# A change to a kernel

A Trainium2 kernel in raw Bass. Each change is traced through the code before it is run; then its result is given, and at the end why.

## The inputs

From the reference program:

~~~python
D_MODEL = 2048
BATCH = 1
SEQ = 256
DEPTH = 1
HEAD_DIM = 128
N_FOX_HEADS = 8
N_MOBA_HEADS = 8
FOX_WIDTH = N_FOX_HEADS * HEAD_DIM
MOBA_WIDTH = N_MOBA_HEADS * HEAD_DIM
MIX_WIDTH = FOX_WIDTH + MOBA_WIDTH
FOX_Q_BLOCK = 128
MOBA_BLOCK = 256
MOBA_TOPK = 3
MOBA_Q_CHUNK = 32
REL_BUCKETS = 32
REL_MAX_DIST = 128
N_GROUPS = 4
EXPERTS_PER_GROUP = 4
N_EXPERTS = N_GROUPS * EXPERTS_PER_GROUP
EXPERT_TOPK = 2
D_EXPERT = 512
EPS = 1e-6
NEG = -1e30
kernel_name = 'hymba_fox_moba_hmoe_layer'
_drawn_inputs = setup_inputs
def setup_inputs(seed: int = 0) -> dict:
    key = jax.random.key(seed)
    ks = jax.random.split(key, 20)
    f32 = jnp.float32
    L = DEPTH
    nrm = jax.random.normal
    x = nrm(ks[0], (BATCH, SEQ, D_MODEL), f32)
    attn_norm_g = 1.0 + 0.02 * nrm(ks[1], (L, D_MODEL), f32)
    w_qkv = nrm(ks[2], (L, D_MODEL, 3 * MIX_WIDTH), f32) * D_MODEL ** -0.5
    w_fg = nrm(ks[3], (L, D_MODEL, N_FOX_HEADS), f32) * (0.1 * D_MODEL ** -0.5)
    w_in = jnp.concatenate([w_qkv, w_fg], axis=-1)
    b_forget = 4.0 + 0.5 * nrm(ks[4], (L, N_FOX_HEADS), f32)
    fox_out_norm_g = 1.0 + 0.02 * nrm(ks[5], (L, FOX_WIDTH), f32)
    moba_out_norm_g = 1.0 + 0.02 * nrm(ks[6], (L, MOBA_WIDTH), f32)
    rel_bias = 0.5 * nrm(ks[7], (N_MOBA_HEADS, REL_BUCKETS), f32)
    w_out = nrm(ks[8], (L, MIX_WIDTH, D_MODEL), f32) * MIX_WIDTH ** -0.5
    ffn_norm_g = 1.0 + 0.02 * nrm(ks[9], (L, D_MODEL), f32)
    w_group_router = nrm(ks[10], (L, D_MODEL, N_GROUPS), f32) * D_MODEL ** -0.5
    b_group_router = 0.01 * nrm(ks[11], (L, N_GROUPS), f32)
    w_expert_router = nrm(ks[12], (L, D_MODEL, N_GROUPS, EXPERTS_PER_GROUP), f32) * D_MODEL ** -0.5
    b_expert_router = 0.01 * nrm(ks[13], (L, N_GROUPS, EXPERTS_PER_GROUP), f32)
    w_gate = nrm(ks[14], (L, N_EXPERTS, D_MODEL, D_EXPERT), f32) * D_MODEL ** -0.5
    w_up = nrm(ks[15], (L, N_EXPERTS, D_MODEL, D_EXPERT), f32) * D_MODEL ** -0.5
    w_down = nrm(ks[16], (L, N_EXPERTS, D_EXPERT, D_MODEL), f32) * D_EXPERT ** -0.5
    final_norm_g = 1.0 + 0.02 * nrm(ks[17], (D_MODEL,), f32)
    return {'x': x, 'attn_norm_g': attn_norm_g, 'w_in': w_in, 'b_forget': b_forget,
            'fox_out_norm_g': fox_out_norm_g, 'moba_out_norm_g': moba_out_norm_g, 'rel_bias': rel_bias,
            'w_out': w_out, 'ffn_norm_g': ffn_norm_g, 'w_group_router': w_group_router,
            'b_group_router': b_group_router, 'w_expert_router': w_expert_router,
            'b_expert_router': b_expert_router, 'w_gate': w_gate, 'w_up': w_up, 'w_down': w_down,
            'final_norm_g': final_norm_g}
def setup_inputs(seed=0):
    import zlib
    import numpy as np
    out = dict(_drawn_inputs(seed))
    spreads = {}
    factors = {'fox_out_norm_g': 11.647,
     'moba_out_norm_g': 11.44,
     'b_group_router': 27.175,
     'b_expert_router': 62.211,
     'final_norm_g': 7.968,
     'ffn_norm_g': 8.0}
    for name, (base, spread) in spreads.items():
        noise = np.random.default_rng([zlib.crc32(name.encode()), seed]).standard_normal(out[name].shape)
        drawn = base * np.exp(spread * noise) if base else spread * noise
        out[name] = jnp.asarray(drawn.astype(out[name].dtype))
    for name, factor in factors.items():
        out[name] = (out[name] * factor).astype(out[name].dtype)
    return out
~~~

## The kernel

This version passes the check below. Parts that the changes do not touch are left out, as marked.

~~~python
from contextlib import ExitStack
import numpy as np
import concourse.bass as bass
from concourse import mybir
ALU = mybir.AluOpType
ACT = mybir.ActivationFunctionType
AX = mybir.AxisListType
F32 = mybir.dt.float32
F32R = mybir.dt.float32r
I32 = mybir.dt.int32
P = 128
T = 256
HALF = T // P
D = 2048
KD = D // P
HD = 128
HEADS = 16
FOX = 8
GROUP_H = 4
HEAD_GROUPS = HEADS // GROUP_H
NE = 16
F = 512
KF = F // P
CAP = 64
PAIRS = NE // 2
NG = 4
# ... lines 27 to 31 left out
SLOT = 2048
RING = 6
MOE_RING = 16
EARLY = 6
KPS = SLOT // 512
FREE = 1
SLOTS_QKV = 3 * KD // KPS
SLOTS_IN = HEAD_GROUPS * SLOTS_QKV
SLOTS_OUT = (D // 512) * KD // KPS
SLOTS_PAIR = 2 * (2 * KD // KPS + KF * D // SLOT)
SLOTS_PASS = PAIRS * SLOTS_PAIR
N_HALVES = 2 * (SLOTS_IN + SLOTS_OUT)
SPLITS = 4
HALF_SLOT = SLOT // 2
# ... lines 46 to 57 stand in the diff
    def put(name, a):
        a = np.asarray(a).reshape(len(a), -1)
        table[:a.shape[0], COLS[name].start:COLS[name].start + a.shape[1]] = a
    put("ident", np.eye(P))
# ... lines 62 to 67 stand in the diff
    gains = np.concatenate([i[n].reshape(-1) for n in ("attn_norm_g", "fox_out_norm_g", "moba_out_norm_g",
                                                       "ffn_norm_g")])
    put("gT", gains.reshape(3 * KD, P).T)
    put("wf", i["w_in"][0, :, 3 * D:].reshape(KD, P, FOX).transpose(1, 0, 2))
    routers = np.concatenate([i["w_group_router"][0], i["w_expert_router"][0].reshape(D, NE)], 1)
    put("wr", routers.reshape(KD, P, NG + NE).transpose(1, 0, 2))
    put("bf", np.tile(i["b_forget"], (P, HALF)))
    put("rb", np.tile(np.concatenate([i["b_group_router"].reshape(-1), i["b_expert_router"].reshape(-1)]), (P, HALF)))
# ... lines 76 to 90 left out
def layer(nc, x_in, xT_in, small_in, w_in, w_out, w_gate, w_up, w_down, g_final, out):
    ctx = ExitStack()
    with ctx:
        def sem(name):
            return ctx.enter_context(nc.semaphore(name))
        start, attention = ExitStack(), ExitStack()
        def sb(name, shape, dt=F32, until=ctx):
            return until.enter_context(nc.sbuf_tensor(name, shape, dt))
        sb("before_xT", [P, SPLITS * HALF_SLOT * 2 + KD * T], F32, start)
        xT = sb("xT", [P, KD, T], F32, start)
# ... lines 101 to 109 left out
        gfin = sb("gfin", [P, D])
        sg = sb("sg", [P, F])
        hid = sb("hid", [P, F])
        hidT = sb("hidT", [P, KF, P])
        pickD = sb("pickD", [P, HALF, 2 * CAP])
        pickW = sb("pickW", [P, HALF, 2 * CAP])
        y_sum = sb("y_sum", [P, HALF, D])
# ... lines 117 to 120 left out
        sc = sb("sc", [P, 384], F32, attention)
# ... lines 122 to 126 left out
        ring = sb("ring", [P, RING, SLOT])
        x = sb("x", [P, HALF, D])
        both = sb("heads_rows", [P, 4096])
        newT = both[:, :].rearrange("p (k t) -> p k t", k=KD)
# ... lines 131 to 138 left out
        small = sb("small", [P, C_N])
        def of(name, rows_=P):
            return small[0:rows_, COLS[name]]
        ident, tri, ones, strict = of("ident"), of("tri"), of("ones"), of("strict")
        tri_ones = small[:, COLS["tri"].start:COLS["ones"].stop]
        window, ramp, gT = of("window"), of("ramp"), of("gT")
        wf, wr = of("wf"), of("wr")
# ... lines 146 to 159 left out
        ssq = sb("ssq", [P, 24])
        ms = sb("ms", [P, 2])
        sd = sb("sd", [P, 2])
        r0 = sb("r0", [P, 2])
        r1 = sb("r1", [P, 2])
# ... lines 165 to 178 stand in the diff
        halves_used = sem("halves_used")
        moe_in = [sem(f"moe_in{s}") for s in range(MOE_RING)]
# ... lines 181 to 187 left out
        small_pe, small_dve, small_act = sem("small_pe"), sem("small_dve"), sem("small_act")
# ... lines 189 to 198 left out
        x_added = sem("x_added")
        xt_full = sem("xt_full")
# ... lines 201 to 207 stand in the diff
        y_zero = sem("y_zero")
        wt_full, wt_moved = sem("wt_full"), sem("wt_moved")
        gate_read, hid_ready = sem("gate_read"), sem("hid_ready")
        y_moved_act, y_moved_dve = sem("y_moved_act"), sem("y_moved_dve")
        out_ready, out_stored = sem("out_ready"), sem("out_stored")
# ... lines 213 to 215 left out
        w_in_v = w_in.rearrange("o (j k p) n -> (o p) j k n", p=P, k=KPS)
# ... lines 217 to 220 left out
        gT_cols = COLS["gT"].start
        OUT_ORDER = [(kind, cb, 2 * kind + j) for kind in range(2) for cb in range(4) for j in range(2)]
        GATHER_BANKS = (6, 7, 4, 5)
        LAST_BANKS = (0, 1, 6, 7)
        LAST_ORDER = (0, 2, 1, 3)
        XT_BANK = {0: 4, 1: 6, 2: 0, 3: 2}
        OUT_BANKS = {(0, 0): 0, (0, 1): 2, (0, 2): 0, (0, 3): 2, (1, 0): 4, (1, 1): 6, (1, 2): 0, (1, 3): 2}
        def moe_slot(j):
            s = j % MOE_RING
            if s < EARLY:
                return early_a[:, s, :] if s < 4 else early_b[:, s - 4, :]
            s -= EARLY
            return ring[:, (SLOTS_IN + SLOTS_OUT + s) % RING, :] if s < RING else extra[:, s - RING, :]
        def tokens_of(cols):
# ... lines 235 to 242 left out
        def half_block(n):
            s, part = divmod(n, 2)
            return s, s % RING, slice(part * HALF_SLOT, (part + 1) * HALF_SLOT)
        @block.sync
        def _(sp):
            def qkv_load(hg, s, first):
                b, j = divmod(s, KD // KPS)
                kind, half = divmod(hg, 2) if first else (hg // 2, hg % 2)
                col = kind * 3072 + half * 512 + b * 1024
                if not first or s >= RING:
                    sp.wait_ge(halves_split, 2 * (hg * SLOTS_QKV + s - RING + 1))
# ... lines 254 to 265 stand in the diff
                    for h in range(HALF):
                        sp.dma_start(x[:, h, :], x_in[0, h * P:(h + 1) * P, :]).then_inc(x_loaded, 16)
            with sp.Fori(1, HEAD_GROUPS) as hg:
                for s in range(SLOTS_QKV):
                    qkv_load(hg, s, False)
            def moe_load(j, pair, j_in_pair):
# ... lines 272 to 275 left out
                dst = moe_slot(j)
                if w is w_down_v:
                    src = src.rearrange("p o d -> p (o d)")
                else:
                    dst, src = dst.rearrange("p (k f) -> p k f", k=KPS), src.rearrange("p o k f -> p (o k) f")
# ... lines 281 to 313 left out
            for n in range(4):
                h, cols = n // 2, slice(n % 2 * (D // 2), (n % 2 + 1) * (D // 2))
                sp.wait_ge(out_ready, n + 1)
                sp.dma_start(out[0, h * P:(h + 1) * P, cols], x[:, h, cols]).then_inc(out_stored, 16)
            sp.wait_ge(out_stored, 16 * 4)
        @block.scalar
        def _(act):
            own = Own(act, act_step)
            for s in (exps_ready, gate_read, y_moved_act, t_moved):
                act.sem_inc(s, FREE)
            def root(k, cols=slice(0, 2)):
                act.wait_ge(ms_ready, k)
                nc.scalar.activation(sd[:, cols], ms[:, cols], ACT.Sqrt).then_inc(sd_ready, 1)
# ... lines 327 to 333 stand in the diff
            act.wait_ge(first_loaded, 16)
            for k in range(KD):
                if k % 4 == 0:
# ... lines 337 to 348 stand in the diff
                    act.wait_ge(t_full, FREE + 4 * g + a + 1)
                    act.wait_ge(pv_full, FREE + 4 * g + a)
                    nc.scalar.activation(prT[:, :], bank[7][:, 0:3 * P], ACT.Copy).then_inc(t_moved, 1)
                def exps(a):
                    act.wait_ge(nmx_ready, 4 * g + a + 1)
                    act.wait_ge(t_full, FREE + 4 * g + a)
# ... lines 355 to 372 left out
            def period(h, s, attending):
# ... lines 374 to 377 left out
                if s == SLOTS_QKV - 1:
                    act.wait_ge(halves_used, 2 * SLOTS_QKV * h + 2 * s + 2)
                    if attending:
                        act.wait_ge(pv_full, FREE + 4 * h)
                    for half in range(HALF):
                        nc.scalar.activation(v_tok[:, half, :], bank[4 + half][:, :], ACT.Copy,
                                             scale=rs[:, 0, half:half + 1]).then_inc(v_moved, 1)
            for s in range(SLOTS_QKV):
                if s == 4:
                    act.wait_ge(x_loaded, 16 * HALF)
                    for h in range(HALF):
                        nc.scalar.activation((heads, rows)[h][:, :], x[:, h, :], ACT.Square,
# ... lines 390 to 399 stand in the diff
                for s in range(SLOTS_QKV):
                    period(h, s, True)
            def new_x(cb):
                for h in range(HALF):
                    act.wait_ge(x_added, 2 * cb + h + 1)
                    act.wait_ge(squares, HALF + 2 * cb + h)
                    part = slice(cb * 512, (cb + 1) * 512)
                    nc.scalar.activation(sqs[:, :, :].rearrange("p o t -> p (o t)"), x[:, h, part], ACT.Square,
                                         accum_out=ssq[:, 2 + 4 * h + cb:3 + 4 * h + cb]).then_inc(squares, 1)
            def new_xT(cb):
                act.wait_ge(xt_full, 2 * cb + 1)
# ... lines 411 to 426 left out
                    new_x(i // 2 - 5)
            new_xT(2)
# ... lines 429 to 435 stand in the diff
            for h in range(HALF):
                nc.scalar.activation(y_sum[:, h, :], x[:, h, :], ACT.Copy).then_inc(y_begun, 1)
            passes = act.value_load(n_pass[0:1, 0:1], min_val=1, max_val=T // CAP)
            with act.Fori(0, passes) as p:
                with act.Fori(0, PAIRS) as i:
# ... lines 441 to 443 left out
                    act.wait_ge(hid_ready, FREE + q)
                    nc.scalar.activation(sg[:, :], bank[0][:, :], ACT.Silu).then_inc(gate_read, 1)
# ... lines 446 to 465 left out
        def _(pool):
            nc.gpsimd.memset(lf[:, :, FOX:], 0.0).then_inc(lf_zero, 1)
            nc.gpsimd.memset(sqs[:, :, :], 0.0).then_inc(sq_added, 1)
            pool.wait_ge(first_loaded, 16)
            pool.wait_ge(small_loaded, 16)
            for w, n, gains in ((wf, FOX, gT[:, 0:KD]), (wr, NG + NE, gT[:, 2 * KD:3 * KD])):
                by_block = w[:, 0:KD * n].rearrange("p (k n) -> p k n", k=KD)
                nc.gpsimd.tensor_tensor(by_block, by_block, gains.unsqueeze(2).to_broadcast([P, KD, n]),
                                        ALU.mult).then_inc(wsmall_ready, 1)
            pool.wait_ge(small_dve, 1)
            pool.dma_start(band_dram.ap(), band).then_inc(band_stored, 16)
            pool.wait_ge(band_stored, 16)
# ... lines 478 to 484 stand in the diff
            def group_bias(g):
                pool.wait_ge(bias_loaded, 32 * (g + 1))
                if g:
                    pool.wait_ge(s_moved, FREE + 4 * g)
# ... lines 489 to 492 left out
                if g < HEAD_GROUPS - 1:
                    pool.wait_ge(bias_ready, g + 1)
                    cols = slice(GROUP_H * (g + 1), GROUP_H * (g + 2))
                    pool.dma_start(windows[:, :, :], band_v[:, cols, :]).then_inc(bias_loaded, 16)
                    pool.dma_start(c_keys[:, :, :], c_v[:, cols, :]).then_inc(bias_loaded, 16)
            group_bias(0)
            for n in range(HEADS):
                pool.wait_ge(o_hi_ready, n + 1)
                pool.wait_ge(sq_added, 1 + n)
                dst = sqs[:, n // FOX, :]
                nc.gpsimd.tensor_tensor(dst, dst, sq[:, :], ALU.add).then_inc(sq_added, 1)
# ... lines 504 to 510 stand in the diff
            own = Own(dve, dve_step)
            for s in (s_moved, y_moved_dve, hid_ready, pr_ready, o_moved):
                dve.sem_inc(s, FREE)
            def rsqrt(k, sums, width, row=None, cols=slice(0, 2), beside=None):
                nc.vector.tensor_scalar(ms[:, cols], sums, 1.0 / width, EPS, ALU.mult, ALU.add).then_inc(ms_ready, 1)
                if beside:
                    beside()
                dve.wait_ge(ms_ready, k)
                dve.wait_ge(sd_ready, k + (k > 4))
                guess, error = r0[:, cols], r1[:, cols]
                own(nc.vector.reciprocal(guess, sd[:, cols]))
                own(nc.vector.tensor_tensor(error, guess, guess, ALU.mult))
                own(nc.vector.tensor_tensor(error, error, ms[:, cols], ALU.mult))
                own(nc.vector.tensor_scalar(error, error, -0.5, 1.5, ALU.mult, ALU.add))
                own(nc.vector.tensor_tensor(rs[:, k - 1 if row is None else row, cols], guess, error, ALU.mult))
            def low(h, n):
                s, at, cols = half_block(n)
                done = 2 * SLOTS_QKV * h + n
                dve.wait_ge(halves_hi, done + 1)
                ins = nc.vector.tensor_tensor(w_lo[:, n % SPLITS, :], ring[:, at, cols],
                                              w_hi[:, n % SPLITS, :].bitcast(F32), ALU.subtract)
                ins.then_inc(halves_split, 1)
            dve.wait_ge(small_pe, 1)
            nc.vector.tensor_copy(band, bank[7][0:HEADS, 0:384]).then_inc(small_dve, 1)
            for k in range(KD):
                dve.wait_ge(hT_hi_ready, k + 1)
# ... lines 537 to 548 stand in the diff
                    dve.wait_ge(s_full, 4 * g + a + 1)
                    if a == 0:
                        dve.wait_ge(bias_ready, g + 1)
                    dve.wait_ge(exps_ready, FREE + 4 * g + a)
# ... lines 553 to 557 left out
                    dve.wait_ge(s_moved, FREE + 4 * g + a + 1)
# ... lines 559 to 588 left out
            def period(h, s, attending):
# ... lines 590 to 600 left out
                    by_head(h, 4, qT, 0, rsq_rows, q_moved)
                if s == 9:
# ... lines 603 to 608 stand in the diff
                        last = nc.vector.tensor_scalar(pr[:, half * P:(half + 1) * P], ident,
# ... lines 610 to 626 stand in the diff
                                                   op1=ALU.add).then_inc(small_dve, 1)
                if s == 7:
                    dve.wait_ge(small_act, 1)
                    dve.wait_ge(lf_zero, 1)
# ... lines 631 to 637 stand in the diff
            with dve.Fori(1, HEAD_GROUPS) as h:
                for s in range(SLOTS_QKV):
                    period(h, s, True)
            def add_out(kind, cb):
                i = OUT_ORDER.index((kind, cb, 2 * kind + 1))
                dve.wait_ge(halves_used, 2 * (SLOTS_IN + i + 1))
                for h in range(HALF):
                    part = x[:, h, cb * 512:(cb + 1) * 512]
                    ins = nc.vector.scalar_tensor_tensor(
# ... lines 647 to 681 left out
            TT, TR = nc.vector.tensor_tensor, nc.vector.tensor_reduce
            ALL4 = [P, HALF, NG, EG]
            def by_group(v):
                return v.rearrange("p h (g e) -> p h g e", g=NG)
            def step(*together):
                own(together[-1])
            def per_group(v):
                return v.unsqueeze(3).to_broadcast(ALL4)
            ramp4 = ramp.unsqueeze(1).to_broadcast([P, HALF, NG])
            ramp44 = ramp.unsqueeze(1).unsqueeze(1).to_broadcast(ALL4)
            lg, le = rt[:, :, 0:4], by_group(rt[:, :, 4:20])
            best1, best2, first = rt[:, :, 40:44], rt[:, :, 44:48], rt[:, :, 48:52]
            hit, hot1, hot2, rest = (by_group(rt[:, :, n:n + NE]) for n in (52, 68, 84, 100))
# ... lines 695 to 707 stand in the diff
            step(TT(hit, le, per_group(best1), ALU.is_equal), TT(g_hit, lg, per_half(g_best), ALU.is_equal))
            step(TT(hit, hit, ramp44, ALU.mult), TT(g_hit, g_hit, ramp4, ALU.mult))
            step(TR(first, hit, AX.X, ALU.max), TR(g_first, g_hit, AX.X, ALU.max))
            step(TT(hot1, hit, per_group(first), ALU.is_equal), TT(g_hot, g_hit, per_half(g_first), ALU.is_equal))
# ... lines 712 to 722 left out
            TT(wide_mask, hot1, per_group(g_hot), ALU.mult).then_inc(small_dve, 1)
            TT(exp_e, le, per_group(best1), ALU.subtract)
            TT(exp_g, lg, per_half(g_best), ALU.subtract).then_inc(small_dve, 1)
            dve.wait_ge(small_act, 2)
            step(TR(e_sum, exp_e, AX.X, ALU.add), TR(g_sum, exp_g, AX.X, ALU.add))
# ... lines 728 to 763 stand in the diff
                            xeT[:, 4 * c:4 * c + 4, :],
# ... lines 765 to 770 stand in the diff
                        dve.wait_ge(scat_full, 8 * q + n + 1)
                        part = y_sum[:, h, cb * 512:(cb + 1) * 512]
                        nc.vector.tensor_tensor(part, part, bank[7 - n % 2][:, :], ALU.add).then_inc(scat_moved, 1)
                    dve.wait_ge(wt_full, FREE + q + 1)
                    nc.vector.tensor_copy(pickWT[:, :], bank[2][:, 0:T]).then_inc(wt_moved, 1)
# ... lines 776 to 781 stand in the diff
                                              bank[2 + cb][:, :]).then_inc(y_moved_dve, 1)
                nc.vector.tensor_scalar(window, window, float(CAP), None, ALU.add).then_inc(window_ready, 1)
                dve.wait_ge(window_ready, p + 1)
            def add_last(n):
                h, cb = n // 4, LAST_ORDER[n % 4]
                dve.wait_ge(scat_full, passes * (8 * PAIRS) + n + 1)
                part = y_sum[:, h, cb * 512:(cb + 1) * 512]
                nc.vector.tensor_tensor(part, part, bank[LAST_BANKS[n % 4]][:, :], ALU.add).then_inc(scat_moved, 1)
# ... lines 790 to 810 stand in the diff
                pe.sem_inc(s, FREE)
            def split_product(dst, lhs, rhs, k, cols, rhs_of, first, last):
                hi, lo = lhs[0][:, k, cols], lhs[1][:, k, cols]
                nc.tensor.matmul(dst, hi, rhs_of(rhs[0]), start=first, stop=False)
                nc.tensor.matmul(dst, hi, rhs_of(rhs[1]), start=False, stop=False)
                return nc.tensor.matmul(dst, lo, rhs_of(rhs[0]), start=False, stop=last)
            def half_product(h, n, lhs, dst, k0, k_first, k_last):
                pe.wait_ge(halves_split, 2 * SLOTS_QKV * h + n + 1)
                for half in range(HALF):
                    for kk in range(2):
                        last = split_product(bank[dst + half][:, :], lhs, (w_hi, w_lo), k0 + kk,
                                             slice(half * P, (half + 1) * P),
                                             lambda w, kk=kk: w[:, n % SPLITS, kk * 512:(kk + 1) * 512],
# ... lines 824 to 833 stand in the diff
                             stop=True).then_inc(small_pe, 1)
            def attend(h, s):
                g = h - 1
                def scores(a):
# ... lines 838 to 840 left out
                    pe.wait_ge(s_moved, FREE + 4 * g + a)
                    for qt in range(HALF):
                        dst = bank[6][:, 0:P] if qt == 0 else bank[6][:, P:3 * P]
# ... lines 844 to 846 left out
                def values(a):
# ... lines 848 to 851 left out
                    dst, v = bank[4 + a % 2], v_tok[:, :, a * HD:(a + 1) * HD]
# ... lines 853 to 895 left out
            for s in range(SLOTS_QKV):
                if s == 0:
                    pe.wait_ge(small_dve, 1)
                period(0, s, False)
# ... lines 900 to 919 stand in the diff
            def sums(kind, dst):
                pe.wait_ge(sq_added, 1 + FOX * (kind + 1))
                for half in range(HALF):
                    last = nc.tensor.matmul(dst[:, T + half:T + half + 1], sqs[:, kind, half * P:(half + 1) * P],
# ... lines 924 to 943 stand in the diff
                    if i == 0:
# ... lines 945 to 950 left out
                    if (kind, cb) == (1, 0):
                        pe.wait_ge(o_moved, FREE + HEADS)
# ... lines 953 to 968 left out
                if i in (12, 14):
                    route((i - 12) // 2)
                if i == 14:
# ... lines 972 to 979 stand in the diff
            nc.tensor.matmul(bank[1][:, 2 * NE:3 * NE], ones, mask[:, 0, :], start=False, stop=True,
                             skip_group_check=True).then_inc(routed_pe, 1)
            pe.wait_ge(pass_ready, 1)
            passes = pe.value_load(n_pass[0:1, 0:1], min_val=1, max_val=T // CAP)
            def pair(body, u):
                q = body * 2 + u
                def landed(j):
# ... lines 987 to 995 stand in the diff
                            last = nc.tensor.matmul(bank[GATHER_BANKS[c]][:, k * P:(k + 1) * P],
# ... lines 997 to 1007 stand in the diff
                            kd = KPS * j + k
                            for e in range(2):
                                last = nc.tensor.matmul(bank[m][e * CAP:(e + 1) * CAP, :],
                                                        xeT[:, kd, e * CAP:(e + 1) * CAP],
# ... lines 1012 to 1015 left out
                    if m == 0:
                        pe.wait_ge(y_zero, 1)
                        pe.wait_ge(y_moved_act, FREE + 2 * q)
                        for n in range(8):
                            cb, half = divmod(n, HALF)
                            if n >= 2:
                                pe.wait_ge(scat_moved, 8 * q + n - 1)
# ... lines 1023 to 1029 stand in the diff
                pe.wait_ge(hid_ready, FREE + q + 1)
                for k in range(KF):
                    last = nc.tensor.transpose(bank[6][:, k * P:(k + 1) * P], hid[:, k * P:(k + 1) * P], ident)
# ... lines 1033 to 1050 left out
            for n in range(8):
                half, cb = n // 4, LAST_ORDER[n % 4]
# ... lines 1053 to 1077 left out
~~~

## The check

Each version is built for the chip and then run in the instruction-level simulator with its race detector on. The run must end, and the outputs must be finite and agree with the reference within bounds. A version can fail by a data race, a semaphore race, a deadlock, NaN or inf, wrong values, a read of memory that it has not written, or a refusal by the build. The simulator fills memory that was never written with NaN and refuses most reads of bytes that still belong to an earlier tile.

## Change 1, to the kernel above

~~~diff
--- before.py
+++ after.py
@@ -46,12 +46,12 @@
 assert SLOTS_QKV % RING == 0 and 2 * SLOTS_PAIR % MOE_RING == 0
 COLS, C_N = {}, 0
 for _name, _n in (("gT", 3 * KD), ("relT", HEADS), ("onehot", 384), ("ident", P), ("tri", P), ("ones", P),
-                  ("strict", P), ("window", CAP), ("ramp", 4), ("steps", 4), ("wf", KD * FOX + 88),
-                  ("wr", KD * (NG + NE) + 76), ("bf", HALF * FOX), ("rb", HALF * (NG + NE))):
+                  ("strict", P), ("window", CAP), ("ramp", 4), ("steps", 4), ("wf", KD * FOX + 24),
+                  ("wr", KD * (NG + NE) + 12), ("bf", HALF * FOX), ("rb", HALF * (NG + NE)), ("add4", NG + NE)):
     COLS[_name] = slice(C_N, C_N + _n)
     C_N += _n
 FIRST_COLS = COLS["onehot"].stop
-NARROW = 96
+QUAD = 32
 def small_table(i):
     r = np.arange(P)
     table = np.zeros((P, C_N), np.float32)
@@ -62,6 +62,7 @@
     put("tri", r[:, None] <= r[None, :])
     put("ones", np.ones((P, P)))
     put("strict", r[:, None] < r[None, :])
+    put("add4", r[:, None] % QUAD == np.arange(NG + NE)[None, :])
     put("window", np.tile(np.arange(CAP), (P, 1)))
     put("ramp", np.tile([4, 3, 2, 1], (P, 1)))
     put("steps", np.tile([CAP, 2 * CAP, 3 * CAP], (P, 1)))
@@ -165,14 +166,17 @@
         rs = sb("rs", [P, 5, 2])
         rt = sb("rt", [P, HALF, 160])
         mask = sb("mask", [P, HALF, NE])
-        comb = sb("comb", [P, HALF, NE])
-        pos = sb("pos", [P, HALF, NE])
+        comb = sb("comb", [P, HALF, NE + 2])
+        pos = sb("pos", [P, HALF, NE + 2])
         cmax = sb("cmax", [P, 8])
         less = sb("less", [P, HALF, NG + NE])
         n_pass = sb("n_pass", [1, 1], I32)
         bank = [ctx.enter_context(nc.psum_tensor(f"bank{i}", [P, 512], F32)) for i in range(8)]
         xT_in_s = [sem(f"xT_loaded{c}") for c in range(4)]
         x_loaded, gfin_loaded = sem("x_loaded"), sem("gfin_loaded")
+        first_half_in = sem("first_half_in")
+        parts_ready = sem("parts_ready")
+        parts_moved = sem("parts_moved")
         first_loaded, small_loaded = sem("first_loaded"), sem("small_loaded")
         slot_in = [sem(f"slot_in{s}") for s in range(RING)]
         halves_hi, halves_split = sem("halves_hi"), sem("halves_split")
@@ -201,7 +205,7 @@
         xt_moved_act, xt_moved_dve = sem("xt_moved_act"), sem("xt_moved_dve")
         routed_pe, pass_ready = sem("routed_pe"), sem("pass_ready")
         y_begun = sem("y_begun")
-        picks = sem("picks")
+        pickD_ready, pickW_ready = sem("pickD_ready"), sem("pickW_ready")
         g_full, g_moved = sem("g_full"), sem("g_moved")
         hidT_full, hidT_moved = sem("hidT_full"), sem("hidT_moved")
         scat_full, scat_moved = sem("scat_full"), sem("scat_moved")
@@ -254,12 +258,18 @@
                 sp.dma_start(ring[:, s % RING, :].rearrange("p (k n) -> p k n", k=KPS),
                              w_in_v[:, j, :, bass.ds(col, 512)]).then_inc(slot_in[s % RING], 16)
             sp.dma_start(small[:, 0:FIRST_COLS], small_in[:, 0:FIRST_COLS]).then_inc(first_loaded, 16)
-            for c in range(4):
+            def xT_load(c):
                 sp.dma_start(xT[:, 4 * c:4 * c + 4, :], xT_in[:, 4 * c:4 * c + 4, :]).then_inc(xT_in_s[c], 16)
-                if c < 3:
-                    qkv_load(0, c, True)
-                if c == 0:
-                    sp.dma_start(small[:, FIRST_COLS:], small_in[:, FIRST_COLS:]).then_inc(small_loaded, 16)
+            xT_load(0)
+            for part, landed in enumerate((first_half_in, slot_in[0])):
+                sp.dma_start(ring[:, 0, part * HALF_SLOT:(part + 1) * HALF_SLOT].rearrange("p (k n) -> p k n", k=2),
+                             w_in_v[:, 0, 2 * part:2 * part + 2, 0:512]).then_inc(landed, 16)
+            xT_load(1)
+            qkv_load(0, 1, True)
+            xT_load(2)
+            xT_load(3)
+            qkv_load(0, 2, True)
+            sp.dma_start(small[:, FIRST_COLS:], small_in[:, FIRST_COLS:]).then_inc(small_loaded, 16)
             for s in range(3, SLOTS_QKV):
                 qkv_load(0, s, True)
                 if s == 4:
@@ -327,7 +337,10 @@
             def high(h, n):
                 s, at, cols = half_block(n)
                 done = 2 * SLOTS_QKV * h + n
-                act.wait_ge(slot_in[at], 16 * (SLOTS_QKV // RING * h + s // RING + 1))
+                if isinstance(h, int) and done == 0:
+                    act.wait_ge(first_half_in, 16)
+                else:
+                    act.wait_ge(slot_in[at], 16 * (SLOTS_QKV // RING * h + s // RING + 1))
                 if not (isinstance(h, int) and done < SPLITS):
                     act.wait_ge(halves_used, done - SPLITS + 1)
                 nc.scalar.activation(w_hi[:, n % SPLITS, :], ring[:, at, cols], ACT.Copy).then_inc(halves_hi, 1)
@@ -337,12 +350,9 @@
                     act.wait_ge(xT_in_s[k // 4], 16)
                 nc.scalar.activation(hT_hi[:, k, :], xT[:, k, :], ACT.Copy,
                                      scale=gT[:, k:k + 1]).then_inc(hT_hi_ready, 1)
-                if k == 3:
-                    high(0, 0)
-                if k == 7:
-                    high(0, 1)
-            high(0, 2)
-            high(0, 3)
+                if k in (3, 7):
+                    high(0, k // 2 - 1)
+                    high(0, k // 2)
             def attend(h, s):
                 g = h - 1
                 def turned(a):
@@ -390,10 +400,10 @@
                                              accum_out=ssq[:, h:h + 1]).then_inc(squares, 1)
                     root(1)
                 if s == SLOTS_QKV - 1:
-                    act.wait_ge(small_dve, 2)
+                    act.wait_ge(small_dve, 3)
                 period(0, s, False)
                 if s == 6:
-                    act.wait_ge(small_dve, 3)
+                    act.wait_ge(small_dve, 4)
                     own(nc.scalar.activation(zf[:, 3, :], zf[:, 2, :], ACT.Exp, scale=-1.0))
                     nc.scalar.activation(zf[:, 2, :], zf[:, 3, :], ACT.Ln, bias=1.0).then_inc(small_act, 1)
             with act.Fori(1, HEAD_GROUPS) as h:
@@ -429,7 +439,7 @@
             new_x(3)
             new_xT(3)
             root(4)
-            act.wait_ge(small_dve, 7)
+            act.wait_ge(small_dve, 8)
             nc.scalar.activation(less[:, :, :], less[:, :, :], ACT.Exp).then_inc(small_act, 1)
             act.wait_ge(pass_ready, 1)
             act.dma_start(gfin[:, :], g_final.partition_broadcast(P)).then_inc(gfin_loaded, 16)
@@ -478,7 +488,7 @@
             band_v = bass.AP(tensor=band_dram, offset=0, ap=[[1, P], [384, HEADS], [1, T]])
             c_v = bass.AP(tensor=c_dram, offset=0, ap=[[0, P], [T, HEADS], [1, T]])
             pool.dma_start(windows[:, :, :], band_v[:, 0:GROUP_H, :]).then_inc(bias_loaded, 16)
-            pool.wait_ge(small_dve, 5)
+            pool.wait_ge(small_dve, 6)
             pool.dma_start(c_dram.ap(), crow[:, :]).then_inc(c_stored, 16)
             pool.wait_ge(c_stored, 16)
             pool.dma_start(c_keys[:, :, :], c_v[:, 0:GROUP_H, :]).then_inc(bias_loaded, 16)
@@ -504,7 +514,7 @@
                 if n % GROUP_H == GROUP_H - 1 and n < HEADS - 1:
                     group_bias(n // GROUP_H + 1)
             nc.gpsimd.memset(pickWT[:, :], 0.0)
-            pool.wait_ge(routed_pe, 1)
+            pool.wait_ge(parts_ready, 1)
             nc.gpsimd.memset(y_slots, 0.0).then_inc(y_zero, 1)
         @block.vector
         def _(dve):
@@ -537,12 +547,9 @@
                 nc.vector.scalar_tensor_tensor(out=hT_lo[:, k, :], in0=xT[:, k, :], scalar=gT[:, k:k + 1],
                                                in1=hT_hi[:, k, :].bitcast(F32), op0=ALU.mult,
                                                op1=ALU.subtract).then_inc(hT_ready, 1)
-                if k == 3:
-                    low(0, 0)
-                if k == 7:
-                    low(0, 1)
-            low(0, 2)
-            low(0, 3)
+                if k in (3, 7):
+                    low(0, k // 2 - 1)
+                    low(0, k // 2)
             def attend(h, s, part):
                 g = h - 1
                 def scores(a):
@@ -603,6 +610,8 @@
                     by_head(h, 8, kT, 2, rs_rows, k_moved)
             for s in range(SLOTS_QKV):
                 if s == 4:
+                    dve.wait_ge(small_pe, 2)
+                    nc.vector.tensor_copy(sc[:, 0:T], bank[6][:, 0:T]).then_inc(small_dve, 1)
                     dve.wait_ge(squares, HALF)
                     rsqrt(1, ssq[:, 0:2], D)
                     for half in range(HALF):
@@ -610,17 +619,17 @@
                                                        rs[:, 0, half:half + 1], None, ALU.mult)
                     last.then_inc(small_dve, 1)
                 if s == 6:
-                    dve.wait_ge(small_pe, 3)
+                    dve.wait_ge(small_pe, 4)
                     nc.vector.tensor_copy(rs_rows[:, :], bank[7][:, 0:T])
                     own(nc.vector.tensor_scalar(rsq_rows[:, :], bank[7][:, 0:T], SCALE, None, ALU.mult))
                 period(0, s, False)
                 if s == 5:
-                    dve.wait_ge(small_pe, 2)
+                    dve.wait_ge(small_pe, 3)
                     zb, neg, mag, ln1 = zf[:, 0, :], zf[:, 1, :], zf[:, 2, :], zf[:, 2, :]
                     for half in range(HALF):
                         cols = slice(half * FOX, (half + 1) * FOX)
                         own(nc.vector.scalar_tensor_tensor(
-                            out=zb[:, cols], in0=bank[6][:, half * NARROW:half * NARROW + FOX],
+                            out=zb[:, cols], in0=bank[6][:, T + half * QUAD:T + half * QUAD + FOX],
                             scalar=rs[:, 0, half:half + 1], in1=of("bf")[:, cols], op0=ALU.mult, op1=ALU.add))
                     own(nc.vector.tensor_scalar(neg, zb, 0.0, None, ALU.min))
                     nc.vector.scalar_tensor_tensor(out=mag, in0=neg, scalar=-2.0, in1=zb, op0=ALU.mult,
@@ -631,7 +640,7 @@
                     by_half = [v.rearrange("p (h n) -> p h n", h=HALF) for v in (neg, ln1)]
                     nc.vector.tensor_tensor(lf[:, :, 0:FOX], by_half[1], by_half[0], ALU.subtract).then_inc(small_dve, 1)
                 if s == 9:
-                    dve.wait_ge(small_pe, 4)
+                    dve.wait_ge(small_pe, 5)
                     nc.vector.tensor_copy(crow[:, :], bank[6][0:HEADS, 0:T])
                     nc.vector.tensor_copy(cneg[:, :, :], bank[6][:, T:T + HALF * HEADS].rearrange(
                         "p (h n) -> p h n", h=HALF)).then_inc(small_dve, 1)
@@ -695,13 +704,15 @@
             g_best, g_hit, g_first, g_hot = rt[:, :, 116:117], rt[:, :, 120:124], rt[:, :, 117:118], rt[:, :, 124:128]
             g_sum, e_sum = rt[:, :, 118:119], rt[:, :, 128:132]
             exp_g, exp_e = less[:, :, 0:4], by_group(less[:, :, 4:20])
-            wide_mask, weight = by_group(mask[:, :, :]), by_group(comb[:, :, :])
+            wide_mask, weight = by_group(mask[:, :, :]), by_group(comb[:, :, 0:NE])
             def per_half(v, n=NG):
                 return v.to_broadcast([P, HALF, n])
+            dve.wait_ge(parts_ready, 1)
+            nc.vector.tensor_copy(hid[:, 0:T], bank[4][:, 0:T]).then_inc(parts_moved, 1)
             dve.wait_ge(routed_pe, 1)
             for h in range(HALF):
                 last = nc.vector.scalar_tensor_tensor(
-                    out=rt[:, h, 0:20], in0=bank[4 + h][:, 0:NG + NE], scalar=rs[:, 3, h:h + 1],
+                    out=rt[:, h, 0:20], in0=bank[5][:, h * QUAD:h * QUAD + NG + NE], scalar=rs[:, 3, h:h + 1],
                     in1=of("rb")[:, h * (NG + NE):(h + 1) * (NG + NE)], op0=ALU.mult, op1=ALU.add)
             own(last)
             step(TR(best1, le, AX.X, ALU.max), TR(g_best, lg, AX.X, ALU.max))
@@ -728,36 +739,38 @@
             step(nc.vector.reciprocal(e_sum, e_sum), nc.vector.reciprocal(g_sum, g_sum))
             step(TT(exp_e, exp_e, per_group(e_sum), ALU.mult))
             step(TT(exp_e, exp_e, hot1, ALU.mult))
+            dve.wait_ge(routed_pe, 2)
+            ranks = bank[1][:, 0:HALF * NE].rearrange("p (h e) -> p h e", h=HALF)
+            TR(cmax[:, 1:2], bank[1][:, 2 * NE:3 * NE], AX.X, ALU.max)
+            own(nc.vector.scalar_tensor_tensor(out=pos[:, :, 0:NE], in0=ranks, scalar=1.0, in1=mask[:, :, :],
+                                               op0=ALU.add, op1=ALU.mult))
+            nc.vector.tensor_scalar(cmax[:, 2:5], of("steps")[:, 0:3], cmax[:, 1:2], None, ALU.is_lt)
+            own(nc.vector.tensor_scalar(pos[:, :, 0:NE], pos[:, :, 0:NE], -1.0, None, ALU.add))
+            own(TR(cmax[:, 5:6], cmax[:, 2:5], AX.X, ALU.add))
+            nc.vector.tensor_scalar(n_pass[:, :], cmax[0:1, 5:6], 1.0, None, ALU.add).then_inc(pass_ready, 1)
+            def pick(dst, pair, ready):
+                for half in range(HALF):
+                    for e in range(2):
+                        n = 2 * pair + e
+                        n = slice(n, n + 1) if isinstance(n, int) else bass.ds(n, 1)
+                        weight = rs[:, 3, half:half + 1] if dst is pickD else comb[:, half, n]
+                        last = nc.vector.tensor_scalar(dst[:, half, e * CAP:(e + 1) * CAP], window, pos[:, half, n],
+                                                       weight, ALU.is_equal, ALU.mult)
+                last.then_inc(ready, 1)
+            pick(pickD, 0, pickD_ready)
             step(TR(e_sum, exp_e, AX.X, ALU.add))
             step(nc.vector.reciprocal(e_sum, e_sum))
             step(TT(e_sum, e_sum, g_hot, ALU.mult))
             step(TT(e_sum, e_sum, per_half(g_sum), ALU.mult))
-            TT(weight, exp_e, per_group(e_sum), ALU.mult)
-            dve.wait_ge(routed_pe, 2)
-            ranks = bank[1][:, 0:HALF * NE].rearrange("p (h e) -> p h e", h=HALF)
-            TR(cmax[:, 1:2], bank[1][:, 2 * NE:3 * NE], AX.X, ALU.max)
-            own(nc.vector.scalar_tensor_tensor(out=pos[:, :, :], in0=ranks, scalar=1.0, in1=mask[:, :, :],
-                                               op0=ALU.add, op1=ALU.mult))
-            nc.vector.tensor_scalar(cmax[:, 2:5], of("steps")[:, 0:3], cmax[:, 1:2], None, ALU.is_lt)
-            own(nc.vector.tensor_scalar(pos[:, :, :], pos[:, :, :], -1.0, None, ALU.add))
-            own(TR(cmax[:, 5:6], cmax[:, 2:5], AX.X, ALU.add))
-            nc.vector.tensor_scalar(n_pass[:, :], cmax[0:1, 5:6], 1.0, None, ALU.add).then_inc(pass_ready, 1)
+            step(TT(weight, exp_e, per_group(e_sum), ALU.mult),
+                 nc.vector.tensor_scalar(pos[:, :, NE:], pos[:, :, 0:2], -float(CAP), None, ALU.add))
+            step(nc.vector.tensor_copy(comb[:, :, NE:], comb[:, :, 0:2]))
             dve.wait_ge(pass_ready, 1)
             passes = dve.value_load(n_pass[0:1, 0:1], min_val=1, max_val=T // CAP)
             with dve.Fori(0, passes) as p:
                 with dve.Fori(0, PAIRS) as i:
                     q = p * PAIRS + i
                     base = q * SLOTS_PAIR
-                    dve.wait_ge(wt_full, FREE + q)
-                    for dst in (pickD, pickW):
-                        for half in range(HALF):
-                            for e in range(2):
-                                weight = rs[:, 3, half:half + 1] if dst is pickD else \
-                                    comb[:, half, bass.ds(2 * i + e, 1)]
-                                last = nc.vector.tensor_scalar(
-                                    dst[:, half, e * CAP:(e + 1) * CAP], window, pos[:, half, bass.ds(2 * i + e, 1)],
-                                    weight, ALU.is_equal, ALU.mult)
-                        last.then_inc(picks, 1)
                     for c in range(4):
                         dve.wait_ge(g_full, 4 * q + c + 1)
                         nc.vector.tensor_tensor(
@@ -765,6 +778,8 @@
                             bank[GATHER_BANKS[c]][:, :].rearrange("p (k s) -> p k s", k=4),
                             gT[:, 2 * KD + 4 * c:2 * KD + 4 * c + 4].unsqueeze(2).to_broadcast([P, 4, P]),
                             ALU.mult).then_inc(g_moved, 1)
+                    dve.wait_ge(wt_full, FREE + q)
+                    pick(pickW, i, pickW_ready)
                     dve.wait_ge(y_begun, HALF)
                     for n in range(8):
                         cb, h = divmod(n, HALF)
@@ -776,6 +791,7 @@
                     dve.wait_ge(gate_read, FREE + q + 1)
                     dve.wait_ge(moe_used, base + 16)
                     nc.vector.tensor_tensor(hid[:, :], sg[:, :], bank[1][:, :], ALU.mult).then_inc(hid_ready, 1)
+                    pick(pickD, i + 1, pickD_ready)
                     dve.wait_ge(moe_used, base + SLOTS_PAIR)
                     for cb in range(2, 4):
                         nc.vector.tensor_copy(y_slots[:, cb * 512:(cb + 1) * 512],
@@ -790,21 +806,21 @@
             def total(h):
                 dve.wait_ge(squares, HALF + 8 + 4 * (h + 1))
                 own(nc.vector.tensor_reduce(ssq[:, 20 + h:21 + h], ssq[:, 12 + 4 * h:16 + 4 * h], AX.X, ALU.add))
-            def finish(h):
-                for part in range(2):
-                    cols = slice(part * (D // 2), (part + 1) * (D // 2))
-                    nc.vector.scalar_tensor_tensor(out=x[:, h, cols], in0=y_sum[:, h, cols], scalar=rs[:, 4, h:h + 1],
-                                                   in1=gfin[:, cols], op0=ALU.mult, op1=ALU.mult).then_inc(out_ready, 1)
+            def finish(h, part):
+                cols = slice(part * (D // 2), (part + 1) * (D // 2))
+                nc.vector.scalar_tensor_tensor(out=x[:, h, cols], in0=y_sum[:, h, cols], scalar=rs[:, 4, h:h + 1],
+                                               in1=gfin[:, cols], op0=ALU.mult, op1=ALU.mult).then_inc(out_ready, 1)
             for n in range(6):
                 add_last(n)
             total(0)
             rsqrt(5, ssq[:, 20:21], D, row=4, cols=slice(0, 1), beside=lambda: add_last(6))
             add_last(7)
             dve.wait_ge(gfin_loaded, 16)
-            finish(0)
+            finish(0, 0)
             total(1)
-            rsqrt(6, ssq[:, 21:22], D, row=4, cols=slice(1, 2))
-            finish(1)
+            rsqrt(6, ssq[:, 21:22], D, row=4, cols=slice(1, 2), beside=lambda: finish(0, 1))
+            finish(1, 0)
+            finish(1, 1)
         @block.tensor
         def _(pe):
             for s in (pv_full, wt_full, t_full):
@@ -824,10 +840,15 @@
                                              k0 + kk == k_first, k0 + kk == k_last)
                 last.then_inc(halves_used, 1)
             def narrow_product(dst, tokens, w, n, ks, first, last):
+                for k in ks:
+                    quad = slice(k % 4 * QUAD, (k % 4 + 1) * QUAD)
+                    ins = nc.tensor.matmul(dst[quad, 0:T], w[:, k * n:k * n + QUAD], tokens[:, k, :],
+                                           start=k < first + 4, stop=k > last - 4)
+                return ins
+            def add_quarters(dst, parts, n):
                 for half in range(HALF):
-                    for k in ks:
-                        ins = nc.tensor.matmul(dst[half], tokens[:, k, half * P:(half + 1) * P],
-                                               w[:, k * n:k * n + NARROW], start=k == first, stop=k == last)
+                    ins = nc.tensor.matmul(dst[:, half * QUAD:half * QUAD + n], parts[:, half * P:(half + 1) * P],
+                                           of("add4")[:, 0:n], start=True, stop=True)
                 return ins
             pe.wait_ge(first_loaded, 16)
             nc.tensor.matmul(bank[7][0:HEADS, 0:384], of("relT", BUCKETS + 1), of("onehot", BUCKETS + 1), start=True,
@@ -900,20 +921,22 @@
                 if s == 3:
                     pe.wait_ge(small_loaded, 16)
                     pe.wait_ge(wsmall_ready, 1)
-                    narrow_product([bank[6][:, half * NARROW:(half + 1) * NARROW] for half in range(HALF)], xT,
-                                   wf, FOX, range(KD), 0, KD - 1).then_inc(small_pe, 1)
+                    narrow_product(bank[6], xT, wf, FOX, range(KD), 0, KD - 1).then_inc(small_pe, 1)
+                if s == 4:
+                    pe.wait_ge(small_dve, 2)
+                    add_quarters(bank[6][:, T:], sc, FOX).then_inc(small_pe, 1)
                 if s == 5:
-                    pe.wait_ge(small_dve, 2)
+                    pe.wait_ge(small_dve, 3)
                     nc.tensor.matmul(bank[7][:, 0:T], ones, pr[:, 0:T], start=True, stop=True).then_inc(small_pe, 1)
                 if s == 8:
-                    pe.wait_ge(small_dve, 4)
+                    pe.wait_ge(small_dve, 5)
                     nc.tensor.matmul(bank[6][0:HEADS, 0:T], lf[:, 0, :], tri_ones, start=True, stop=False)
                     nc.tensor.matmul(bank[6][0:HEADS, P:T], lf[:, 1, :], tri, start=False, stop=True)
                     nc.tensor.matmul(bank[6][:, T:T + HEADS], tri, lf[:, 0, :], start=True, stop=True)
                     nc.tensor.matmul(bank[6][:, T + HEADS:T + 2 * HEADS], ones, lf[:, 0, :], start=True, stop=False)
                     nc.tensor.matmul(bank[6][:, T + HEADS:T + 2 * HEADS], tri, lf[:, 1, :], start=False,
                                      stop=True).then_inc(small_pe, 1)
-            pe.wait_ge(small_dve, 5)
+            pe.wait_ge(small_dve, 6)
             with pe.Fori(1, HEAD_GROUPS) as h:
                 for s in range(SLOTS_QKV):
                     period(h, s, True)
@@ -924,20 +947,19 @@
                                             ones[:, 0:1], start=True, stop=True)
                 last.then_inc(sums_full, 1)
             def new_xT(cb):
-                pe.wait_ge(x_added, 2 * cb + 2)
-                for k in range(4 * cb, 4 * cb + 4):
-                    for half in range(HALF):
+                for half in range(HALF):
+                    pe.wait_ge(x_added, 2 * cb + half + 1)
+                    for k in range(4 * cb, 4 * cb + 4):
                         at = k % 2 * T + half * P
                         last = nc.tensor.transpose(bank[XT_BANK[cb] + k % 4 // 2][:, at:at + P],
                                                    x[:, half, k * P:(k + 1) * P], ident)
-                    if k % 2:
-                        last.then_inc(xt_full, 1)
+                        if half and k % 2:
+                            last.then_inc(xt_full, 1)
             def route(cb):
                 pe.wait_ge(xt_moved_act, cb + 1)
                 pe.wait_ge(xt_moved_dve, cb + 1)
                 pe.wait_ge(wsmall_ready, 2)
-                return narrow_product([bank[4 + half][:, 0:NARROW] for half in range(HALF)], newT, wr, NG + NE,
-                                      range(4 * cb, 4 * cb + 4), 0, KD - 1)
+                return narrow_product(bank[4], newT, wr, NG + NE, range(4 * cb, 4 * cb + 4), 0, KD - 1)
             for i, (kind, cb, j) in enumerate(OUT_ORDER):
                 dst = OUT_BANKS[kind, cb]
                 if j == 2 * kind:
@@ -972,8 +994,10 @@
                     new_xT(2)
             route(2)
             new_xT(3)
-            route(3).then_inc(routed_pe, 1)
-            pe.wait_ge(small_dve, 6)
+            route(3).then_inc(parts_ready, 1)
+            pe.wait_ge(parts_moved, 1)
+            add_quarters(bank[5], hid, NG + NE).then_inc(routed_pe, 1)
+            pe.wait_ge(small_dve, 7)
             masks = mask[:, :, :].rearrange("p h e -> p (h e)")
             nc.tensor.matmul(bank[1][:, 0:2 * NE], strict, masks, start=True, stop=False, skip_group_check=True)
             nc.tensor.matmul(bank[1][:, NE:3 * NE], ones, masks, start=False, stop=False, skip_group_check=True)
@@ -987,9 +1011,11 @@
                     j += u * SLOTS_PAIR
                     pe.wait_ge(moe_in[j % MOE_RING], 16 * (j // MOE_RING + 1) + body * (16 * 2 * SLOTS_PAIR // MOE_RING))
                     return moe_slot(j)
-                pe.wait_ge(picks, 2 * q + 1)
-                pe.wait_ge(y_moved_dve, FREE + 2 * q)
-                for c in range(4):
+                def gather(c):
+                    if c == 0:
+                        pe.wait_ge(pickD_ready, q + 1)
+                    if c == 2:
+                        pe.wait_ge(y_moved_dve, FREE + 2 * q)
                     for k in range(4):
                         for half in range(HALF):
                             kd = 4 * c + k
@@ -997,11 +1023,15 @@
                                                     x[:, half, kd * P:(kd + 1) * P], pickD[:, half, :],
                                                     start=(half == 0), stop=(half == HALF - 1))
                     last.then_inc(g_full, 1)
-                pe.wait_ge(g_moved, 4 * q + 4)
-                pe.wait_ge(gate_read, FREE + q)
-                pe.wait_ge(hid_ready, FREE + q)
+                gather(0)
                 for m in range(2):
                     for j in range(KD // KPS):
+                        if m == 0 and j < 3:
+                            gather(j + 1)
+                        if m == 0:
+                            pe.wait_ge(g_moved, 4 * q + j + 1)
+                        if j == 0:
+                            pe.wait_ge((gate_read, hid_ready)[m], FREE + q)
                         at = 2 * (m * (KD // KPS) + j)
                         s = [landed(at + e) for e in range(2)]
                         for k in range(KPS):
@@ -1023,7 +1053,7 @@
                             nc.tensor.matmul(bank[7 - n % 2][:, :], pickWT[:, half * P:(half + 1) * P],
                                              y_slots[:, cb * 512:(cb + 1) * 512], start=True,
                                              stop=True).then_inc(scat_full, 1)
-                        pe.wait_ge(picks, 2 * q + 2)
+                        pe.wait_ge(pickW_ready, q + 1)
                         for half in range(HALF):
                             last = nc.tensor.transpose(bank[2][:, half * P:(half + 1) * P], pickW[:, half, :], ident)
                         last.then_inc(wt_full, 1)
~~~

### Trace

1. Hunks in the diff's order.
 - Table: `wf` becomes KD*FOX+24, `wr` KD*20+12, and `add4` (20 columns) is new.
 - `comb` and `pos` widen to NE+2.
 - New semaphores: `first_half_in`, `parts_ready`, `parts_moved`, and `pickD_ready`/`pickW_ready` in place of `picks`.
 - SP: load order changes and ring slot 0 loads in halves. ACT: `high` waits and the `small_dve` numbers. Pool: wait numbers and `parts_ready`.
 - DVE: `low` order, `sc` copy of bank 6, `hid` copy of bank 4, picks moved, `finish` split.
 - PE: `narrow_product` by quadrants, `add_quarters`, half-outer `new_xT`, `route` into bank 4, gathers interleaved with the gate products.

2. Are the weight slices in bounds? For k = 15, `w[:, k*n:k*n+QUAD]` ends at 120+32 = 152 = 128+24, and at 300+32 = 332 = 320+12. Extra stationary columns are the next block's weights or the table's zeros, so the junk rows are finite, and `add4` multiplies them by zero. In bounds.

3. Do the four quadrant groups clear each other? The Trainium skill's PSUM page states that a first matmul clears the 2 KiB bank on the quadrants it writes. k = 0..3 start quadrants 0..3 and k = 12..15 stop them. Each quadrant has its own group, and start partitions 0/32/64/96 are legal column tiles.

4. Ring slot 0: `first_half_in` covers columns 0:1024 and `slot_in[0]` covers 1024:2048. `high(0, 0)` waits on the first, and `high(0, 1)` waits `slot_in[0]` >= 16. `low` waits `halves_hi`, which follows both. At k = 3, `k // 2 - 1` gives 0 and 1; at k = 7, 2 and 3. Those four splits use the four free `w_hi` slots.

5. `small_dve` is now band 1, `sc` 2, `pr` 3, `mag` 4, `lf` 5, `cneg` 6, mask 7, exps 8. PE waits 2, 3, 5, 6, 7; ACT 3, 4, 8; Pool 6. `small_pe` is band 1, narrow 2, quarters 3, ones 4, scan 5, and DVE waits 2, 4, 3, 5 at s = 4, 6, 5 (after its period), 9. All agree. DVE at s = 4 waits for PE's s = 3 work, and PE's `add_quarters` at s = 4 waits for the copy that DVE issues next: no cycle in the printed lines.

6. The late `small_loaded`: PE waits for it at s = 3 before `wf` and `add4`. DVE's `ident` read at s = 4 now follows `small_pe` 2, hence that load. `sc` is written only after the last narrow matmul, so an overlay on `xT` would not matter to PE.

7. `new_xT`, at cb = 3. The new lines are `for half in range(HALF): pe.wait_ge(x_added, 2 * cb + half + 1)`, then all four k into `bank[XT_BANK[cb] + k % 4 // 2]`. With half = 0 the wait is `x_added` >= 7. `XT_BANK[3]` is 2, so k = 12, 13 write bank 2 and k = 14, 15 write bank 3, columns 0:128 and 256:384. Does anything still read bank 3?

8. `OUT_BANKS[(1, 3)]` is also 2, and `half_product` writes `bank[dst + half]`: bank 2 holds the product for token half 0, bank 3 for half 1. `add_out` loops `for h in range(HALF)` on `part = x[:, h, ...]`. Its operand line is left out, but adding half h's product means reading `bank[dst + h]`. ACT's `act.wait_ge(x_added, 2 * cb + h + 1)` before reading `x[:, h, part]` shows one increment per half. So value 7 says only that half 0 was added; the add reading bank 3 is reported by value 8.

9. The old code waited `2 * cb + 2` = 8 before any transpose, which covered both banks. The new code asks for 8 only at half = 1. PE may therefore write bank 3 for k = 14, 15 while DVE reads all 512 columns of it for h = 1. DVE issues that add right behind the first, and it streams 512 elements, while PE has only two 128-column transposes into bank 2 before it turns to bank 3.

10. Does another wait close it? For cb = 3, `route(2)` stands before `new_xT(3)` and waits `xt_moved_act` and `xt_moved_dve` >= 3. That would order the add only if DVE moved block 2 after `add_out(1, 3)`. The DVE loop is left out; ACT's printed order is `new_xT(2)`, then `new_x(3)`, `new_xT(3)`, and PE issues `new_xT(2)` at i = 14, ahead of the i = 15 product that `add_out(1, 3)` needs. The natural DVE order puts the move first, so that wait covers nothing. The same pairing holds at cb = 0, 1, 2: banks 4, 6, 0 for both products and transposes. No printed line closes it.

11. The Trainium skill's PSUM page says a TensorE write and a VectorE read on one bank and quadrant at once collide, and that the hardware does not arbitrate. Here the same bytes are also overwritten, so a late read would add transposed data.

12. Remaining routing. `route(3)` increments `parts_ready`. Matmuls complete in order, so all of bank 4 is complete when DVE copies it to `hid`. PE waits `parts_moved`, then writes bank 5 columns 0:20 and 32:52, which DVE reads after `routed_pe` 1. `hid` is next written in the expert loop, after PE's read. Pool's `y_slots` memset follows all `newT` reads by PE.

13. Expert loop: `pick(pickD, i + 1)` at i = 7 reads columns 16, 17 of `pos`, written as `pos - CAP` before the loop. With the old `window` this equals the next pass's comparison. It follows `moe_used` base+16, so the gathers of pair q are done. `gather(0)` waits `pickD_ready` q+1, which DVE raises after all of q-1's scatter reads of banks 6 and 7. `gather(2)` waits `y_moved_dve` for banks 4 and 5. `gate_read` guards bank 0 and `hid_ready` bank 1. These hold.

14. Tail: `finish` emits (0,0), (0,1), (1,0), (1,1), the order of SP's `out_ready` counts.

15. The finding that matters is in `new_xT`: the wait was split by token half, while the banks are split by k. The first transposes overwrite the second half's bank before its add is known to have read it. The residual doubt is the hidden DVE order, which would have to cover all four blocks. The forecast is a data race on a PSUM bank between PE's transposes and DVE's `add_out`.

Verdict before the run: it fails with a data race (chance of passing: 17 in 100).

### Result

The version failed with a data race.

~~~text
PsumBankConflict: PSUM bank conflict (core 0): PE WRITE(bank5) and the earlier DVE READ(bank5) both use PSUM bank 5, partitions 0-31, and nothing orders them: the earlier instruction is DVE instruction #321 and engine PE is only synchronized with DVE instructions through #320.
Prior Instruction I-2211 : DVE TensorScalarPtr out=[dt.float32@x_set+2048:[[4096, 128], [1, 512]]] in=[dt.float32@bank5_set:[[512, 128], [1, 512]], dt.float32@rs_set+5:[[10, 128], [1, 1]], dt.float32@x_set+2048:[[4096, 128], [1, 512]]] op0=AluOpType.mult reverse0=False op1=AluOpType.add reverse1=False apply_transpose=False is_tensor_scalar_addr=False is_scalar_tensor_tensor=True is_tensor_tensor_scan=False negate_second_output=False  update:S[x_added]++1
Current Instruction I-4159 :  PE Matmult out=[dt.float32@bank5_set:[[512, 128], [1, 128]]] in=[dt.float32@small_set+448:[[1592, 128], [1, 128]], dt.float32@x_set+256:[[4096, 128], [1, 128]]] start_tensor_calc=True stop_tensor_calc=True is_transpose=True tile_size=(128, 128) tile_position=(0, 0) 
~~~

## Trying a fix

Step 9 found this fault, with the bank pairing of step 8. I-2211 is the add of `x[:, 1, 0:512]` from bank 5, DVE #321; I-4159 is PE's transpose of `x[:, 0, 256:384]` (k = 2), synchronized only through #320, the half-0 add. The k = 2, 3 transposes need `x_added` >= 2 * cb + 2; k = 0, 1 can keep the early start.

~~~diff
--- before.py
+++ after.py
@@ -951,4 +951,6 @@
                     pe.wait_ge(x_added, 2 * cb + half + 1)
                     for k in range(4 * cb, 4 * cb + 4):
+                        if k % 4 == 2:
+                            pe.wait_ge(x_added, 2 * cb + 2)
                         at = k % 2 * T + half * P
                         last = nc.tensor.transpose(bank[XT_BANK[cb] + k % 4 // 2][:, at:at + P],
~~~

The first two transposes of half 0 touch only the lower bank, whose add `x_added` 2 * cb + 1 reports. The added wait puts both DVE reads before any write of the upper bank, for all four blocks. It adds no cycle: neither add waits for these transposes, and the older code asked for the same value earlier. What remains is a second fault hidden behind this one, in the routing or the expert loop, whose printed counts and banks agree. Chance of passing: 87 in 100.

The patched version passed the check.

The run confirms the forecast: with the `x_added` wait at `k % 4 == 2` the check passes, though the patched version was not run on a chip. It cures the fault and keeps the k = 0, 1 early start. It gives up that start for half 0's k = 2, 3; at half 1 the wait repeats one already met. Only block 0's race was shown. That #320 is the half-0 add is inferred, since `add_out`'s operand line is left out.

## Why change 1 failed

The deciding rule, from the code: a wait covers a bank only if the awaited count takes in that bank's last reader, and here transpose banks go by k while product banks go by half. Before the change one wait, `2 * cb + 2`, preceded every transpose of a block and covered both banks.

The result on a chip can be wrong when the two accesses overlap in time: by the PSUM page a collision raises an error and mostly corrupts the reads. It can also be wrong without a collision, where the add reads bytes that a transpose has already overwritten.

The trace in hindsight. The trace's forecast was right. Steps 7 to 9 decided it, and they hold. They worked the numbers at cb = 3; the reported pair is the cb = 0 case, which step 10 includes with bank 4 as the base. Step 8 inferred the add's bank, since its operand line is left out, and the message confirms it for block 0. Step 10's "natural DVE order" at cb = 3 was a guess, and no run reported a race at blocks 1 to 3. The patched version adds the wait to all four blocks, so its pass does not tell which of those three needed it.

To carry over. When one semaphore wait is split into finer waits, list for each new wait every bank or buffer written between it and the next wait, and check that the counts awaited by then cover the last reader of each, especially when the loop index of the wait is not the index that selects the bank.
